# A change to a kernel

A Trainium2 kernel in Tile. Each change is traced through the code before it is run; then its result is given, and at the end why.

## The inputs

From the reference program:

~~~python
D_MODEL = 1024
BATCH = 1
SEQ = 256
DEPTH = 2
CHUNK = 64
Q_BLOCK = 128
D_MIX = D_MODEL
LRU_WIDTH = D_MIX // 2
LRU_BLOCKS = 8
LRU_BLOCK_W = LRU_WIDTH // LRU_BLOCKS
CONV_W = 4
RG_C = 8.0
ATTN_WIDTH = D_MIX - LRU_WIDTH
DIFF_HEADS = 4
DIFF_VDIM = ATTN_WIDTH // DIFF_HEADS
DIFF_DH = DIFF_VDIM // 2
ROPE_THETA = 10000.0
D_IN = 2 * LRU_WIDTH + 3 * ATTN_WIDTH
D_FF = 3 * D_MODEL
N_EXPERTS = 8
TOP_K = 2
N_DENSE = (DEPTH + 1) // 2
N_MOE = DEPTH // 2
EPS = 1e-6
MAX_OFFSET_CHUNKS = 64
kernel_name = 'hybrid_rglru_diffattn_moe_adaln'
~~~

The reference program's inputs, by name, type and shape:

~~~text
x: float32 [1, 256, 1024]
c: float32 [1, 1024]
positions: int32 [1, 256]
ada_w: float32 [2, 1024, 6144]
ada_b: float32 [2, 6144]
ln1_g: float32 [2, 1024]
ln2_g: float32 [2, 1024]
w_in: float32 [2, 1024, 2560]
conv_w: float32 [2, 4, 512]
conv_b: float32 [2, 512]
gate_a_w: float32 [2, 8, 64, 64]
gate_a_b: float32 [2, 512]
gate_x_w: float32 [2, 8, 64, 64]
gate_x_b: float32 [2, 512]
lru_lambda: float32 [2, 512]
lam_q1: float32 [2, 64]
lam_k1: float32 [2, 64]
lam_q2: float32 [2, 64]
lam_k2: float32 [2, 64]
subln_g: float32 [2, 128]
w_out: float32 [2, 1024, 1024]
ffn_w_gate: float32 [1, 1024, 3072]
ffn_w_up: float32 [1, 1024, 3072]
ffn_w_down: float32 [1, 3072, 1024]
moe_router: float32 [1, 1024, 8]
moe_w_gate: float32 [1, 8, 1024, 3072]
moe_w_up: float32 [1, 8, 1024, 3072]
moe_w_down: float32 [1, 8, 3072, 1024]
final_g: float32 [1024]
~~~

## The kernel

This version passes the check below. Parts that the changes do not touch are left out, as marked.

~~~python
import math
from contextlib import ExitStack
import numpy as np
import concourse.bass as bass
import concourse.tile as tile
from concourse import mybir
F32 = mybir.dt.float32
F32R = mybir.dt.float32r
I32 = mybir.dt.int32
U32 = mybir.dt.uint32
AF = mybir.ActivationFunctionType
ALU = mybir.AluOpType
AX = mybir.AxisListType
PSUM = bass.MemoryType.PSUM
P = 128
D = 1024
S = 256
NT = S // P
NK = D // P
L = 2
H = 4
NE = 8
DFF = 3072
NU = DFF // 512
# ... lines 25 to 37 stand in the diff
        self.ctx, self.tc, self.nc, self.a = ctx, tc, tc.nc, a
        ctx.enter_context(tc.manual_schedule())
        self.const = ctx.enter_context(tc.tile_pool(name="const", bufs=1))
        self.rawp = ctx.enter_context(tc.tile_pool(name="rawp", bufs=RAW_BUFS))
        self.whp = ctx.enter_context(tc.tile_pool(name="whp", bufs=SPLIT_BUFS))
        self.wlp = ctx.enter_context(tc.tile_pool(name="wlp", bufs=SPLIT_BUFS))
        self.small = ctx.enter_context(tc.tile_pool(name="small", bufs=2))
        self.more = None
# ... lines 46 to 48 left out
        self.ready = []
        self.later = []
        self.dbg = {}
    def want(self, ap):
        self.stream.append([ap, None])
    def raw_chunk(self, ap):
        pool = self.rawp
        if self.more is not None:
            self.turn = (self.turn + 1) % (RAW_BUFS + MORE_RAW)
            if self.turn < MORE_RAW:
                pool = self.more
        t = pool.tile([P, 4096], F32, tag="raw", name="raw")
        self.nc.sync.dma_start(t, ap)
        return t
    def split_next(self):
# ... lines 64 to 68 left out
        raw = self.stream[c][1][:, h:h + PIECE]
        wh = self.whp.tile([P, PIECE], F32R, tag="wh", name="wh")
        wl = self.wlp.tile([P, PIECE], F32R, tag="wl", name="wl")
        nc.scalar.activation(wh, raw, AF.Copy)
        nc.vector.tensor_tensor(wl, raw, wh.bitcast(F32), op=ALU.subtract)
        for q in range(0, PIECE, 1024):
# ... lines 75 to 83 stand in the diff
        for e in self.later:
            e[0] -= 1
        due = [e for e in self.later if e[0] <= 0]
        self.later = [e for e in self.later if e[0] > 0]
        for e in due:
            e[1]()
# ... lines 90 to 92 left out
    def mm3(self, out, xh, xl, wh, wl, start, stop, w_stationary=False):
# ... lines 94 to 102 left out
    def setup(self, tmp):
        nc, a, const = self.nc, self.a, self.const
        cst = const.tile([P, C_N], F32, name="cst")
        par = const.tile([P, L, Q_N], F32, name="par")
        ccol = const.tile([P, NK], F32, name="ccol")
        self.x = const.tile([P, NT, D], F32, name="x")
        pos = tmp.tile([P, S + NT], I32, name="pos")
        lam = tmp.tile([P, L, 4, 64], F32, name="lam")
        self.rout = const.tile([P, NK, NE], F32, name="rout")
        dma = nc.sync.dma_start
        dma(ccol, a["ccol"])
        self.ahead = [self.raw_chunk(a["ada"][0, 0, 0])]
        dma(cst, a["cst"])
        dma(pos, a["pos"])
        dma(par, a["par"])
        self.ahead.append(self.raw_chunk(a["ada"][0, 0, 1]))
        dma(self.x, a["x"])
        dma(lam, a["lam"])
        self.ahead.append(self.raw_chunk(a["ada"][0, 0, 2]))
        self.load_layer(0)
# ... lines 123 to 138 stand in the diff
        ang = tmp.tile([P, S], F32, tag="ang", name="ang")
        nc.vector.tensor_scalar(ang, posf[:, :S], inv, None, op0=ALU.mult)
        magic = 12582912.0
        self.sincos = self.pre.tile([P, 2, S], F32, name="sincos")
        for i in range(2):
            n = tmp.tile([P, S], F32, tag="nturn", name="nturn")
            nc.vector.tensor_scalar(n, ang, 1.0 / (2 * math.pi), 0.25 * i, op0=ALU.mult, op1=ALU.add)
            nc.vector.tensor_scalar(n, n, magic, None, op0=ALU.add)
            nc.vector.tensor_scalar(n, n, magic, None, op0=ALU.subtract)
            r = tmp.tile([P, S], F32, tag="rang", name="rang")
            c1 = 6.28125
            c2 = float(np.float32(round((2 * math.pi - c1) * 2 ** 20) / 2 ** 20))
            c3 = 2 * math.pi - c1 - c2
            nc.vector.scalar_tensor_tensor(r, n, -c1, ang, op0=ALU.mult, op1=ALU.add)
            nc.vector.scalar_tensor_tensor(r, n, -c2, r, op0=ALU.mult, op1=ALU.add)
            nc.vector.scalar_tensor_tensor(r, n, -c3, r, op0=ALU.mult, op1=ALU.add)
            if i:
                nc.vector.tensor_scalar(r, r, math.pi / 2, None, op0=ALU.add)
            nc.vector.tensor_scalar(r, r, 3.1415925, -3.1415925, op0=ALU.min, op1=ALU.max)
            nc.scalar.activation(self.sincos[:, i, :], r, AF.Sin)
        chi = tmp.tile([P, S + NT], I32, tag="chi", name="chi")
        nc.vector.tensor_scalar(chi, pos, 6, None, op0=ALU.arith_shift_right)
        chf = tmp.tile([P, S + NT], F32, tag="chf", name="chf")
        nc.vector.tensor_copy(chf, chi)
        self.mask = self.pre.tile([P, NT, S], F32, name="mask")
        for t in range(NT):
            nc.vector.tensor_scalar(self.mask[:, t, :], chf[:, :S], chf[:, S + t:S + t + 1], -3e38,
                                    op0=ALU.is_gt, op1=ALU.mult)
        self.nlam = const.tile([P, L], F32, name="nlam")
        pr = tmp.tile([P, L, 2, 64], F32, tag="pr", name="pr")
        nc.vector.tensor_tensor(pr, lam[:, :, 0:4:2, :], lam[:, :, 1:4:2, :], op=ALU.mult)
        dots = tmp.tile([P, L, 2], F32, tag="dots", name="dots")
        nc.vector.tensor_reduce(dots, pr, axis=AX.X, op=ALU.add)
        nc.scalar.activation(dots, dots, AF.Exp)
        nc.vector.tensor_tensor(self.nlam, dots[:, :, 1], dots[:, :, 0], op=ALU.subtract)
        for l in range(L):
            nc.vector.tensor_scalar(self.nlam[:, l:l + 1], self.nlam[:, l:l + 1], -LINIT[l], None, op0=ALU.add)
        lamr = par[:, :, Q_LAM:Q_LAM + 4]
        sp = tmp.tile([P, L, 4], F32, tag="sp", name="sp")
        ab = tmp.tile([P, L, 4], F32, tag="ab", name="ab")
        nc.scalar.activation(ab, lamr, AF.Abs)
        u = tmp.tile([P, L, 4], F32, tag="spu", name="spu")
        nc.scalar.activation(u, ab, AF.Exp, scale=-1.0)
        den = tmp.tile([P, L, 4], F32, tag="spd", name="spd")
        nc.vector.tensor_scalar(den, u, 2.0, None, op0=ALU.add)
        nc.vector.reciprocal(den, den)
        z = tmp.tile([P, L, 4], F32, tag="spz", name="spz")
        nc.vector.tensor_tensor(z, u, den, op=ALU.mult)
        z2 = tmp.tile([P, L, 4], F32, tag="spz2", name="spz2")
        nc.vector.tensor_tensor(z2, z, z, op=ALU.mult)
        acc = tmp.tile([P, L, 4], F32, tag="spacc", name="spacc")
        nc.vector.memset(acc, 2.0 / 17)
        for k in range(7, -1, -1):
            nc.vector.tensor_tensor(acc, acc, z2, op=ALU.mult)
            nc.vector.tensor_scalar(acc, acc, 2.0 / (2 * k + 1), None, op0=ALU.add)
        nc.vector.tensor_tensor(acc, acc, z, op=ALU.mult)
        nc.vector.tensor_scalar(sp, lamr, -1.0, 0.0, op0=ALU.mult, op1=ALU.max)
        nc.vector.tensor_tensor(sp, sp, acc, op=ALU.add)
        self.sp4 = const.tile([P, L, 4], F32, name="sp4")
        self.spm8 = const.tile([P, L, 4], F32, name="spm8")
        nc.vector.tensor_scalar(self.sp4, sp, 4.0, None, op0=ALU.mult)
        nc.vector.tensor_scalar(self.spm8, sp, -8.0, None, op0=ALU.mult)
        self.subg = const.tile([P, L], F32, name="subg")
# ... lines 202 to 204 left out
    def load_layer(self, l):
        nc = self.nc
        self.rows = []
        for g in range(3):
            row = self.pre.tile([P, 512], F32, tag=f"row{g}", name=f"row{g}")
            nc.gpsimd.memset(row, 0.0)
            nc.sync.dma_start(row[0:P:32], self.a["adab"][l, :, g])
            self.rows.append(row)
    def ada(self, l, g, row):
        nc = self.nc
        ps = self.psum.tile([P, 512], F32, tag="ada", name="adaps")
        for i in range(4):
            raw = self.ahead.pop(0) if self.ahead else self.raw_chunk(self.a["ada"][l, g, i])
            raw = raw.rearrange("p (k c) -> p k c", k=2)
# ... lines 219 to 225 stand in the diff
        yield
    def mod_cols(self, row, w, name):
        nc = self.nc
        cp = self.psum.tile([P, 4, 4], F32, tag="tr", name="colps")
        for q in range(4):
            nc.tensor.matmul(cp[:, q, :], lhsT=row[:, q * P:(q + 1) * P], rhs=self.sel, start=True, stop=True)
# ... lines 232 to 245 stand in the diff
        nc.vector.tensor_scalar(v, ss, 1.0 / n, EPS, op0=ALU.mult, op1=ALU.add)
        k = self.small.tile([P, cnt], I32, tag=name + "k", name=name + "k")
        nc.vector.tensor_scalar(k, v.bitcast(I32), 1, None, op0=ALU.arith_shift_right)
        y = self.small.tile([P, cnt], F32, tag=name + "y", name=name + "y")
        nc.vector.tensor_scalar(y.bitcast(I32), k, -1.0, 1597463007.0, op0=ALU.mult, op1=ALU.add)
        u = self.small.tile([P, cnt], F32, tag=name + "u", name=name + "u")
        for _ in range(3):
            nc.vector.tensor_tensor(u, y, y, op=ALU.mult)
            nc.vector.scalar_tensor_tensor(u, u, -0.5, v, op0=ALU.mult, op1=ALU.mult)
            nc.vector.scalar_tensor_tensor(y, u, 1.5, y, op0=ALU.add, op1=ALU.mult)
        return y
    def rstd(self, wide):
        nc = self.nc
        ss = self.small.tile([P, NT], F32, tag="ss", name="ss")
        for t in range(NT):
            nc.scalar.activation(wide("junk"), self.x[:, t, :], AF.Square, accum_out=ss[:, t:t + 1])
        return self.rsqrt(ss, D, NT, "rn")
    def normed(self, wide):
        nc = self.nc
        r = self.rstd(wide)
        xn = [wide("xn") for _ in range(NT)]
# ... lines 267 to 269 left out
    def wide(self, name):
        return self.pre.tile([P, D], F32, tag="xn", name=name, bufs=2)
    def flipped(self, xn):
        out = []
        for b in range(0, NK, 2):
            ps = self.psum.tile([P, 2, S], F32, tag="h", name="hps")
            for i in range(2):
                for t in range(NT):
                    self.nc.tensor.transpose(ps[:, i, t * P:(t + 1) * P], xn[t][:, (b + i) * P:(b + i + 1) * P],
                                             self.ident)
            out.append(ps)
# ... lines 281 to 296 stand in the diff
        if act:
            nc.scalar.activation(hi, src, AF.Copy)
        else:
            nc.vector.tensor_copy(hi, src)
        nc.vector.tensor_tensor(lo, src, hi.bitcast(F32), op=ALU.subtract)
    def gain(self, lng, sc, name):
        g = self.small.tile([P, NK], F32, tag=name, name=name, bufs=1)
        self.nc.vector.scalar_tensor_tensor(g, sc, 1.0, lng, op0=ALU.add, op1=ALU.mult)
        return g
    def proj_T(self, hh, hl, done):
        for half in range(2):
            ps = self.psum.tile([P, 2, S], F32, tag="z", name="zps")
            for m in range(2):
                wh, wl = self.quarter(NK)
                for k in range(NK):
                    self.mm3(ps[:, m, :], hh[:, k, :], hl[:, k, :], wh[:, k, :], wl[:, k, :],
                             k == 0, k == NK - 1, w_stationary=True)
                if m:
                    done(half, ps)
                yield
    def columns(self, ps, xh, xl):
        for g in range(4):
            wh, wl = self.quarter(2)
            for t in range(len(ps)):
                ts = slice(t * P, (t + 1) * P)
                for kk in range(2):
                    k = 2 * g + kk
                    self.mm3(ps[t], xh[:, k, ts], xl[:, k, ts], wh[:, kk, :], wl[:, kk, :], k == 0, k == NK - 1)
# ... lines 325 to 328 left out
                ts = slice(t * P, (t + 1) * P)
                for n in range(2):
                    self.mm3(ps[t][n], xh[:, b, ts], xl[:, b, ts], wh[:, n, :], wl[:, n, :],
                             first and b == 0, last and b == 3)
    def rope(self, za, zb, name):
# ... lines 334 to 346 stand in the diff
        return out
# ... lines 348 to 354 stand in the diff
        nc.scalar.activation(xr[:, 2 * g:2 * g + 2, 3:], zps, AF.Copy)
        for i in (2 * g, 2 * g + 1):
            w = par[:, l, Q_CW + 4 * i:Q_CW + 4 * i + 4]
            nc.scalar.activation(xc[:, i, :], zps[:, i % 2, :], AF.Identity, scale=w[:, 3:4],
                                 bias=par[:, l, Q_CB + i:Q_CB + i + 1])
        for i in (2 * g, 2 * g + 1):
            w = par[:, l, Q_CW + 4 * i:Q_CW + 4 * i + 4]
            for j in range(3):
                nc.vector.scalar_tensor_tensor(xc[:, i, :], xr[:, i, j:j + S], w[:, j:j + 1], xc[:, i, :],
                                               op0=ALU.mult, op1=ALU.add)
    def lru_gates(self, l):
        nc = self.nc
        self.gates = []
        for which, qb in ((0, Q_BA), (1, Q_BX)):
            gt = self.work.tile([P, 4, S], F32, tag=f"gate{which}", name=f"gate{which}")
            for g in range(2):
                ps = self.psum.tile([P, 2, S], F32, tag="s", name="gps")
                for m in range(2):
                    i = 2 * g + m
                    nc.tensor.matmul(ps[:, m, :], lhsT=self.gw[:, which * 4 + i, :], rhs=self.xc[:, i, :],
                                     start=True, stop=True)
                for m in range(2):
                    i = 2 * g + m
                    nc.scalar.activation(gt[:, i, :], ps[:, m, :], AF.Sigmoid,
                                         bias=self.par[:, l, qb + i:qb + i + 1])
            self.gates.append(gt)
    def lru_decay(self, l):
        nc = self.nc
        r, ig = self.gates
        th = self.wide("th").rearrange("p (a b) -> p a b", a=4)
        a0 = self.wide("a0").rearrange("p (a b) -> p a b", a=4)
        self.th, self.a0 = th, a0
        for i in range(4):
            nc.scalar.activation(th[:, i, :], r[:, i, :], AF.Tanh, scale=self.sp4[:, l, i:i + 1])
            nc.scalar.activation(a0[:, i, :], r[:, i, :], AF.Exp, scale=self.spm8[:, l, i:i + 1])
        nc.vector.tensor_tensor(ig, ig, self.xc, op=ALU.mult)
        nc.vector.scalar_tensor_tensor(th, a0, 1.0, th, op0=ALU.add, op1=ALU.mult)
        nc.vector.tensor_scalar(a0, th, -1.0, 1.0, op0=ALU.mult, op1=ALU.add)
        nc.vector.scalar_tensor_tensor(th, th, 2.0, th, op0=ALU.subtract, op1=ALU.mult)
    def lru_scan(self):
        nc = self.nc
        r, ig = self.gates
        nc.scalar.activation(self.th, self.th, AF.Sqrt, scale=-1.0)
        nc.vector.tensor_tensor(ig, ig, self.th, op=ALU.mult)
# ... lines 399 to 414 stand in the diff
            for g in range(2):
                for b in range(2):
                    nc.tensor.matmul(ps[:, g, :], lhsT=qr[rows, b, g, t * P:(t + 1) * P], rhs=kr[rows, b, g, :],
                                     start=(b == 0), stop=(b == 1))
            nc.vector.scalar_tensor_tensor(s[:, c], ps, SCALE, self.mask[:, t:t + 1, :].to_broadcast([P, 2, S]),
                                           op0=ALU.mult, op1=ALU.add)
        mx = self.small.tile([P, 2, 2], F32, tag="mx", name="mx")
        nc.vector.tensor_reduce(mx, s, axis=AX.X, op=ALU.max, negate=True)
        sm = self.small.tile([P, 2, 2], F32, tag="sums", name="sums")
        for c in range(2):
            for g in range(2):
                nc.scalar.activation(s[:, c, g, :], s[:, c, g, :], AF.Exp, bias=mx[:, c, g:g + 1],
                                     accum_out=sm[:, c, g:g + 1])
        rc = self.small.tile([P, 2, 2], F32, tag="rc", name="rc")
        nc.vector.reciprocal(rc, sm)
        nc.vector.tensor_scalar(rc[:, 1], rc[:, 1], self.nlam[:, l:l + 1], None, op0=ALU.mult)
        for g in range(2):
            nc.scalar.activation(s[:, 1, g, :], s[:, 1, g, :], AF.Copy, scale=rc[:, 1, g:g + 1])
            nc.vector.scalar_tensor_tensor(s[:, 0, g, :], s[:, 0, g, :], rc[:, 0, g:g + 1], s[:, 1, g, :],
                                           op0=ALU.mult, op1=ALU.add)
        return s[:, 0]
    def attend(self, hp, s, v, ops):
        nc = self.nc
        tp = self.psum.tile([P, 2, NT, P], F32, tag="tr", name="pT")
# ... lines 439 to 442 left out
        nc.scalar.activation(pT, tp, AF.Copy)
        for g in range(2):
            h = hp + 2 * g
            for j in range(NT):
                nc.tensor.matmul(ops[:, h, :], lhsT=pT[:, g, j, :], rhs=v[:, j, h * P:(h + 1) * P],
                                 start=(j == 0), stop=(j == NT - 1))
# ... lines 449 to 459 stand in the diff
        nc = self.nc
        ts = slice(t * P, (t + 1) * P)
        tp = self.psum.tile([P, H, P], F32, tag="tr", name="oT")
        for h in range(H):
            nc.tensor.transpose(tp[:, h, :], o[:, h, :], self.ident)
        nc.scalar.activation(hi[:, 4:8, ts], tp, AF.Copy, scale=self.subg[:, l:l + 1])
        nc.vector.scalar_tensor_tensor(lo[:, 4:8, ts], tp, self.subg[:, l:l + 1], hi[:, 4:8, ts].bitcast(F32),
                                       op0=ALU.mult, op1=ALU.subtract)
    def out_proj(self, c, ps, hi, lo):
        self.rows_of(ps, hi[:, 4 * c:4 * c + 4], lo[:, 4 * c:4 * c + 4], c == 0, c == 1)
    def residual(self, ps, grow):
        nc = self.nc
# ... lines 472 to 478 stand in the diff
        nc = self.nc
        hh = self.work.tile([P, 4, nt * P], F32R, tag="fh", name="fh", bufs=2)
        hl = self.work.tile([P, 4, nt * P], F32R, tag="fl", name="fl", bufs=2)
        sg = [self.work.tile([P, 512], F32, tag="sg", name="sg", bufs=2) for t in range(nt)]
        gate = [self.psum.tile([P, 512], F32, tag="gu", name="gps") for _ in range(nt)]
        self.columns(gate, xh, xl)
        def act():
            for t in range(nt):
                nc.scalar.activation(sg[t], gate[t], AF.Silu)
        self.after(1, act)
        up = [self.psum.tile([P, 512], F32, tag="gu", name="ups") for _ in range(nt)]
        self.columns(up, xh, xl)
# ... lines 491 to 493 left out
        def flip(t):
            tp = self.psum.tile([P, 4, P], F32, tag="tr", name="hT")
            for b in range(4):
                nc.tensor.transpose(tp[:, b, :], sg[t][:, b * P:(b + 1) * P], self.ident)
            self.after(1, lambda: self.cut(hh[:, :, t * P:(t + 1) * P], hl[:, :, t * P:(t + 1) * P], tp, act=True))
        self.after(1, mul)
        for t in range(nt):
            self.after(3 + t, lambda t=t: flip(t))
        return hh, hl
    def down_unit(self, u, ps, hT):
        self.rows_of(ps, hT[0], hT[1], u == 0, u == NU - 1)
    def want_glu(self, g, u, d):
        order = []
        for i in range(NU + 1):
            if i < NU:
                order += [g[i], u[i]]
            if i > 0:
                order.append(d[i - 1])
        for ap in order:
            self.want(ap)
    def layer_mix(self, l, flipped, fill):
        nc = self.nc
        def run(n):
            for _ in range(n):
                next(fill, None)
        hh, hl = self.modulated_T(flipped, self.gain1, self.shift1)
        got = {}
        def put(name, then=None):
            def done(half, ps):
                got[name, half] = ps
                if then is not None:
                    then(half, ps)
            return done
        def roped(name):
            def then(half, ps):
                if half:
                    def fn():
                        got[name] = self.rope(got[name, 0], got[name, 1], name)
                    self.after(1, fn)
            return then
        def soft(t, hp):
            got["s", t, hp] = self.softmax(l, got["q"], got["k"], hp, t)
        def att(t, hp):
            if hp == 0:
                got["o", t] = self.psum.tile([P, H, P], F32, tag="o", name="ops")
            self.attend(hp, got["s", t, hp], v, got["o", t])
        def norm(t):
            got["on", t] = self.head_norm(got["o", t])
        for _ in self.proj_T(hh, hl, put("q", roped("q"))):
            pass
        self.gw = self.pre.tile([P, 8, P], F32, tag="gw", name="gw")
        nc.sync.dma_start(self.gw, self.a["gw"][l])
        for _ in self.proj_T(hh, hl, put("k", roped("k"))):
# ... lines 547 to 587 stand in the diff
    def first_mod(self, l, k0, setup=()):
        steps = self.ada(l, 0, self.rows[0])
        for _ in setup:
            pass
        xn = self.normed(self.wide)
        for _ in range(k0):
            next(steps)
        flipped = self.flipped(xn)
        for _ in steps:
            pass
        self.shift1 = self.mod_cols(self.rows[0], 0, "shift1")
        sc = self.mod_cols(self.rows[0], 1, "scale1")
        self.gain1 = self.gain(self.par[:, l, Q_LN1:Q_LN1 + NK], sc, "gain1")
        return flipped
    def last_mod(self, l):
        xn = self.normed(self.wide) if l == 0 else None
        for _ in self.ada(l, 2, self.rows[2]):
            pass
        self.shift2 = self.mod_cols(self.rows[1], 1, "shift2")
        sc = self.mod_cols(self.rows[2], 0, "scale2")
# ... lines 608 to 614 stand in the diff
        ps = [[self.psum.tile([P, 512], F32, tag="acc", name="dps") for _ in range(2)] for _ in range(NT)]
        hT = None
        self.second_gate()
        nc.sync.dma_start(self.rout, self.a["rout"])
        for u in range(NU):
            new = self.glu_unit(u, NT, hh, hl)
# ... lines 621 to 625 left out
        self.residual(ps, self.g2)
    def route(self, xn):
        nc, small = self.nc, self.small
        lps = [self.psum.tile([P, NE], F32, tag="gu", name="lps") for _ in range(NT)]
        for b, ps in zip(range(0, NK, 2), self.flipped(xn)):
            hf = self.work.tile([P, 2, S], F32, tag="ef", name="hf", bufs=2)
            for i in range(2):
                g, s = self.gain2[:, b + i:b + i + 1], self.shift2[:, b + i:b + i + 1]
                if i:
                    nc.scalar.activation(hf[:, i, :], ps[:, i, :], AF.Identity, scale=g, bias=s)
                else:
                    nc.vector.tensor_scalar(hf[:, i, :], ps[:, i, :], g, s, op0=ALU.mult, op1=ALU.add)
            for t in range(NT):
                for i in range(2):
                    nc.tensor.matmul(lps[t], lhsT=hf[:, i, t * P:(t + 1) * P], rhs=self.rout[:, b + i, :],
                                     start=(b + i == 0), stop=(b + i == NK - 1))
        gate = self.const.tile([P, NT, NE], F32, tag="gates", name="gates")
        mem = self.const.tile([P, NT, NE], F32, tag="member", name="member")
        for t in range(NT):
# ... lines 645 to 653 left out
            nc.vector.tensor_scalar(e, top[:, 0:2], top[:, 0:1], None, op0=ALU.subtract)
            nc.scalar.activation(e, e, AF.Exp)
            sm = small.tile([P, 1], F32, tag="tops", name="tops")
            nc.vector.tensor_tensor(sm, e[:, 0:1], e[:, 1:2], op=ALU.add)
            nc.vector.reciprocal(sm, sm)
            nc.vector.tensor_scalar(e, e, sm, None, op0=ALU.mult)
# ... lines 660 to 663 left out
            nc.vector.tensor_tensor(mem[:, t, :], m1, m2, op=ALU.add)
            nc.vector.tensor_scalar(m1, m1, e[:, 0:1], None, op0=ALU.mult)
            nc.vector.scalar_tensor_tensor(gate[:, t, :], m2, e[:, 1:2], m1, op0=ALU.mult, op1=ALU.add)
        rk = self.psum.tile([P, NT + 1, NE], F32, tag="tr", name="rk")
# ... lines 668 to 672 left out
        rank = self.const.tile([P, NT, NE], F32, tag="rank", name="rank")
        nc.vector.scalar_tensor_tensor(rank, rk[:, 0:NT, :], 1.0, mem, op0=ALU.add, op1=ALU.mult)
        nc.vector.tensor_scalar(rank, rank, 1.0, None, op0=ALU.subtract)
        cnt = small.tile([P, 1], F32, tag="cnt", name="cnt")
        nc.vector.tensor_reduce(cnt, rk[:, NT, :], axis=AX.X, op=ALU.max)
        self.most = self.const.tile([P, 1], I32, tag="most", name="most")
        nc.vector.tensor_copy(self.most, cnt)
        return rank, gate
    def place(self, rank, e, base, out, dt_cols):
        nc = self.nc
        for t in range(NT):
            if base:
                nc.vector.tensor_scalar(out[:, t, dt_cols], self.iota, float(base), rank[:, t, e:e + 1],
                                        op0=ALU.add, op1=ALU.is_equal)
# ... lines 687 to 689 left out
    def gather_pair(self, e0, rank, xh, xl):
        nc, work = self.nc, self.work
# ... lines 692 to 696 left out
        for j in range(2):
            tp = self.psum.tile([P, NT, P], F32, tag="tr", name="plT")
# ... lines 699 to 701 left out
            nc.scalar.activation(pt, tp, AF.Copy)
            pts.append(pt)
            outs.append((work.tile([P, NK, P], F32R, tag="eh", name="eh", bufs=3),
                         work.tile([P, NK, P], F32R, tag="el", name="el", bufs=3)))
        self.pairs.append((outs, pts))
        for b in range(0, NK, 2):
            ps = self.psum.tile([P, 2, 2 * P], F32, tag="sc", name="gaps")
# ... lines 709 to 714 left out
            for i in range(2):
                nc.scalar.activation(ef[:, i, :], ps[:, i, :], AF.Identity,
                                     scale=self.gain2[:, b + i:b + i + 1], bias=self.shift2[:, b + i:b + i + 1])
            for j in range(2):
                self.cut(outs[j][0][:, b:b + 2, :], outs[j][1][:, b:b + 2, :], ef[:, :, j * P:(j + 1) * P])
            yield
    def scatter(self, e, y, pt, gate):
        nc, work = self.nc, self.work
        parts = []
        for n in range(2):
            ns = slice(n * 512, (n + 1) * 512)
            yf = work.tile([P, 512], F32, tag="yf", name="yf")
            nc.vector.tensor_tensor(yf, y[n], self.g2[:, ns], op=ALU.mult)
            yh = work.tile([P, 512], F32R, tag="yh", name="yh", bufs=2)
            yl = work.tile([P, 512], F32R, tag="yl", name="yl", bufs=2)
            self.cut(yh, yl, yf, act=True)
            parts.append((yh, yl))
            yield
        for n in range(2):
            ns = slice(n * 512, (n + 1) * 512)
            yh, yl = parts[n]
            for t in range(NT):
                ps = self.psum.tile([P, 512], F32, tag="sc", name="scps")
# ... lines 738 to 740 left out
                nc.vector.scalar_tensor_tensor(self.x[:, t, ns], ps, gate[:, t, e:e + 1], self.x[:, t, ns],
                                               op0=ALU.mult, op1=ALU.add)
    def spread(self, first, every, steps):
        def fn():
# ... lines 745 to 748 left out
            self.after(every, fn)
        self.after(first, fn)
    def experts(self):
        nc, a = self.nc, self.a
        xh = self.moe.tile([P, NT, D], F32R, tag="xh", name="xh")
        xl = self.moe.tile([P, NT, D], F32R, tag="xl", name="xl")
        self.work = self.moe
        xn = self.normed(lambda name: self.moe.tile([P, D], F32, tag="eh", name=name, bufs=3))
        for t in range(NT):
            self.cut(xh[:, t, :], xl[:, t, :], xn[t], act=True)
        rank, gate = self.route(xn)
        self.pairs = []
        for _ in self.gather_pair(0, rank, xh, xl):
            pass
        for e in range(NE):
# ... lines 764 to 767 left out
            y = [self.psum.tile([P, 512], F32, tag="y", name="yps") for _ in range(2)]
# ... lines 769 to 786 left out
    def stream_plain(self, e, rank, gate, xh, xl):
        nc, work, a = self.nc, self.work, self.a
        pl = work.tile([P, NT, 2 * P], F32R, tag="pl", name="pl2", bufs=2)[:, :, 0:P]
        self.place(rank, e, P, pl, slice(0, P))
        tp = self.psum.tile([P, NT, P], F32, tag="tr", name="plT2")
# ... lines 792 to 794 left out
        nc.scalar.activation(pt, tp, AF.Copy)
        ef = work.tile([P, NK, P], F32, tag="eh", name="ef2", bufs=3)
        for b in range(0, NK, 4):
            ps = self.psum.tile([P, 4, P], F32, tag="sc", name="gaps2")
# ... lines 799 to 803 left out
            for i in range(4):
                nc.scalar.activation(ef[:, b + i, :], ps[:, i, :], AF.Identity,
                                     scale=self.gain2[:, b + i:b + i + 1], bias=self.shift2[:, b + i:b + i + 1])
        y = [self.psum.tile([P, 512], F32, tag="y", name="yps2") for _ in range(2)]
        for u in range(NU):
            pss = []
            for w in ("mg", "mu"):
                raw = self.raw_chunk(a[w][e, u]).rearrange("p (k c) -> p k c", k=NK)
                ps = self.psum.tile([P, 512], F32, tag="gu", name="gups2")
                for k in range(NK):
                    nc.tensor.matmul(ps, lhsT=ef[:, k, :], rhs=raw[:, k, :], start=(k == 0), stop=(k == NK - 1))
                pss.append(ps)
            s = work.tile([P, 512], F32, tag="sg", name="sg2", bufs=2)
            nc.scalar.activation(s, pss[0], AF.Silu)
            nc.vector.tensor_tensor(s, s, pss[1], op=ALU.mult)
            tp = self.psum.tile([P, 4, P], F32, tag="tr", name="hT2")
# ... lines 820 to 822 left out
            nc.scalar.activation(hT, tp, AF.Copy)
# ... lines 824 to 828 left out
        for _ in self.scatter(e, y, pt, gate):
            pass
    def final(self):
        nc = self.nc
        fg = self.work.tile([P, D], F32, tag="fg", name="fg")
        nc.scalar.dma_start(fg, self.a["final_g"].to_broadcast([P, D]))
        o = self.work.tile([P, NT, D], F32, name="o")
        r = self.rstd(lambda name: self.work.tile([P, D], F32, tag="junk", name=name, bufs=2))
# ... lines 837 to 840 left out
    def build(self):
# ... lines 842 to 853 left out
        ps = self.ctx.enter_context(pool(name="psum", bufs=1, space=PSUM))
        self.psum = Banks(ps, dict(ada=[0], s=[1, 2], z=[3, 4, 5], o=[6], tr=[7], wo=[1, 3, 4, 5], row=[2],
                                   h=[3, 4, 5, 6], gu=[0, 1, 2], acc=[3, 4, 5, 6], y=[3, 4], sc=[5, 6]))
        with pool(name="pre", bufs=1) as self.pre:
            with pool(name="setup", bufs=1) as tmp:
                setup = self.setup(tmp)
                next(setup)
                flipped = self.first_mod(0, 5, setup)
            for l in range(L):
# ... lines 863 to 865 left out
                with pool(name="mix", bufs=1) as self.work:
                    self.layer_mix(l, flipped, self.ada(l, 1, self.rows[1]))
                    xn = self.last_mod(l)
                if l == 0:
                    with pool(name="dense", bufs=1) as self.work:
# ... lines 871 to 877 stand in the diff
class Banks:
    def __init__(self, pool, uses):
        self.pool, self.uses, self.at = pool, uses, {u: 0 for u in uses}
    def tile(self, shape, dtype, tag, name):
        banks = self.uses[tag]
        b = banks[self.at[tag] % len(banks)]
        self.at[tag] += 1
        n = int(np.prod(shape[1:]))
        t = self.pool.tile([P, 512], dtype, tag=f"bank{b}", name=name, bufs=1)[:, :n]
        if len(shape) == 3:
            t = t.rearrange("p (a b) -> p a b", a=shape[1])
        if len(shape) == 4:
            t = t.rearrange("p (a b c) -> p a b c", a=shape[1], b=shape[2])
        return t
def layout(i):
    f = lambda v: np.ascontiguousarray(np.asarray(v))
    r = {}
    W = f(i["ada_w"]).reshape(L, 4, 2, P, 3, 2048)
    r["ada"] = f(W.transpose(0, 4, 1, 3, 2, 5)).reshape(L, 3, 4, P, 4096)
# ... lines 897 to 907 stand in the diff
        out.append(f(w).reshape(L, P, 4096))
    r["win"] = f(np.stack(out, 1))
    rows = lambda w: f(np.moveaxis(w.reshape(w.shape[:-2] + (w.shape[-2] // 512, 4, P, D)), -2, -3)).reshape(
        w.shape[:-2] + (w.shape[-2] // 512, P, 4096))
    colsof = lambda w: f(np.moveaxis(w.reshape(w.shape[:-2] + (NK, P, NU, 512)), (-2, -3, -4), (-4, -3, -2))).reshape(
        w.shape[:-2] + (NU, P, 4096))
    r["wout"] = rows(f(i["w_out"]))
    r["fg"], r["fu"], r["fd"] = colsof(f(i["ffn_w_gate"])[0]), colsof(f(i["ffn_w_up"])[0]), rows(f(i["ffn_w_down"])[0])
    r["mg"], r["mu"], r["md"] = colsof(f(i["moe_w_gate"])[0]), colsof(f(i["moe_w_up"])[0]), rows(f(i["moe_w_down"])[0])
    r["rout"] = f(f(i["moe_router"])[0].reshape(NK, P, NE).transpose(1, 0, 2))
    r["x"] = f(f(i["x"])[0].reshape(NT, P, D).transpose(1, 0, 2))
    r["ccol"] = f(f(i["c"])[0].reshape(NK, P).T)
    pos = f(i["positions"])[0]
    r["pos"] = f(np.concatenate([np.broadcast_to(pos, (P, S)), pos.reshape(NT, P).T], 1))
    lam = np.stack([f(i[n]) for n in ("lam_q1", "lam_k1", "lam_q2", "lam_k2")], 1)
    r["lam"] = f(np.broadcast_to(lam[None], (P,) + lam.shape))
    par = np.zeros((P, L, Q_N), np.float32)
# ... lines 925 to 934 left out
    gw = np.zeros((L, P, 8, P), np.float32)
# ... lines 936 to 938 left out
            for s in range(2):
                gw[:, s * 64:(s + 1) * 64, w * 4 + t, s * 64:(s + 1) * 64] = g[:, 2 * t + s]
    r["gw"] = gw
    cst = np.zeros((P, C_N), np.float32)
    cst[:, C_ID:C_ID + P] = np.eye(P)
# ... lines 944 to 950 stand in the diff
    r["final_g"] = f(i["final_g"]).reshape(1, D)
    return r
def kernel(**inputs):
    import concourse.bacc as bacc
    from concourse.bass_utils import run_bass_kernel_spmd
# ... lines 956 to 959 left out
    aps["out"] = nc.dram_tensor("o_out", (P, NT, D), F32, kind="ExternalOutput").ap()
# ... lines 961 to 963 left out
    o = np.asarray(r.results[0]["o_out"])
    return np.ascontiguousarray(o.transpose(1, 0, 2)).reshape(1, S, D)
~~~

## The check

Each version is built for the chip and then run in the instruction-level simulator with its race detector on. The run must end, and the outputs must be finite and agree with the reference within bounds. A version can fail by a data race, a semaphore race, a deadlock, NaN or inf, wrong values, a read of memory that it has not written, or a refusal by the build. The simulator fills memory that was never written with NaN and refuses most reads of bytes that still belong to an earlier tile. Tile gives a tile its slot at its first write; tiles of one tag take their slots in the order in which the code first writes them, while other ready work may be reordered; a deadlock over slots is found when the kernel is built. The race detector takes semaphore waits and drains, with what follows from them, as order. Queue order serves between TensorE's matmuls and transposes, except in the row-tile case below; on another engine it does not order a compute instruction's write after an earlier compute instruction's read, whatever the distance. It also counts as data races, when nothing orders them, two engines on one PSUM bank and 32-partition quadrant, reads included; two matmuls from different row tiles of one tiling mode into one bank and quadrant; and two Pool instructions in which different Q7 cores both read or both write the same 16 partitions, the cores being counted from each operand's start partition. A wait on an engine's compute instruction covers its earlier compute instructions. Most reads of SBUF or PSUM bytes last written under another tensor's name are refused, padding included.

## Change 1, to the kernel above

~~~diff
--- before.py
+++ after.py
@@ -25,13 +25,13 @@
 EPS = 1e-6
 SCALE = 64 ** -0.5
 LINIT = [0.8 - 0.6 * math.exp(-0.3 * l) for l in range(L)]
-RAW_BUFS = 4
-MORE_RAW = 1
+RAW_BUFS = 5
+MORE_RAW = 0
 PIECE = 1024
 SPLIT_BUFS = 4
 AHEAD = 3
-C_ID, C_TRI, C_IOTA, C_SELB, C_SEL, C_INV = 0, 128, 256, 384, 896, 900
-C_N = 904
+C_ID, C_TRI, C_IOTA, C_SEL, C_INV = 0, 128, 256, 384, 388
+C_N = 392
 Q_LN1, Q_LN2, Q_CW, Q_CB, Q_BA, Q_BX, Q_LAM, Q_SUB, Q_N = 0, 8, 16, 32, 36, 40, 44, 48, 49
 class Kernel:
     def __init__(self, ctx, tc, a):
@@ -75,9 +75,11 @@
             self.ready.append((wh[:, q:q + 1024], wl[:, q:q + 1024]))
     def quarter(self, n):
         self.tick()
+        self.refill()
+        return [w.rearrange("p (a b) -> p a b", a=n) for w in self.ready.pop(0)]
+    def refill(self):
         while len(self.ready) < 1 + AHEAD and self.spos * PIECE < 4096 * len(self.stream):
             self.split_next()
-        return [w.rearrange("p (a b) -> p a b", a=n) for w in self.ready.pop(0)]
     def after(self, n, fn):
         self.later.append([n, fn])
     def tick(self):
@@ -123,16 +125,13 @@
         self.ident = cst[:, C_ID:C_ID + P]
         self.tri = cst[:, C_TRI:C_TRI + P]
         self.iota = cst[:, C_IOTA:C_IOTA + P]
-        self.selb = cst[:, C_SELB:C_SELB + 512].rearrange("p (j m) -> p j m", j=4)
         self.sel = cst[:, C_SEL:C_SEL + 4]
         inv = cst[:, C_INV:C_INV + 1]
         self.par = par
         self.ones = const.tile([P, P], F32, name="ones")
         nc.gpsimd.memset(self.ones, 1.0)
-        sc = const.tile([P, NK], F32, name="sc")
-        nc.scalar.activation(sc, ccol, AF.Silu)
-        self.csil = self.pre.tile([P, NK, 32], F32, name="csil")
-        nc.vector.tensor_copy(self.csil, sc[:, :, None].to_broadcast([P, NK, 32]))
+        self.csil = self.pre.tile([P, NK], F32, name="csil")
+        nc.scalar.activation(self.csil, ccol, AF.Silu)
         yield
         posf = tmp.tile([P, S + NT], F32, tag="posf", name="posf")
         nc.vector.tensor_copy(posf, pos)
@@ -219,7 +218,7 @@
             for kk in range(2):
                 k = 2 * i + kk
                 for j in range(4):
-                    nc.tensor.matmul(ps[32 * j:32 * j + 32, :], lhsT=self.csil[:, k, :],
+                    nc.tensor.matmul(ps[32 * j:32 * j + 32, :], lhsT=self.csil[:, k:k + 1].to_broadcast([P, 32]),
                                      rhs=raw[:, kk, j * 512:(j + 1) * 512], start=(k == 0), stop=(k == NK - 1))
                 yield
         nc.vector.tensor_tensor(row, ps, row, op=ALU.add)
@@ -232,14 +231,12 @@
         cols = self.small.tile([P, 2, 4], F32, tag=name, name=name, bufs=1)
         nc.vector.tensor_copy(cols, cp[:, :, 2 * w:2 * w + 2].rearrange("p q j -> p j q"))
         return cols.rearrange("p j q -> p (j q)")
-    def mod_rows(self, pool, row, w, name):
-        nc = self.nc
-        out = pool.tile([P, D], F32, tag=name, name=name)
+    def mod_rows(self, out, row, w):
+        nc = self.nc
         for jj in range(2):
             gp = self.psum.tile([P, 512], F32, tag="row", name="rowps")
-            nc.tensor.matmul(gp, lhsT=self.selb[:, 2 * w + jj, :], rhs=row, start=True, stop=True)
+            nc.tensor.matmul(gp, lhsT=self.sel[:, 2 * w + jj:2 * w + jj + 1].to_broadcast([P, P]), rhs=row, start=True, stop=True)
             nc.scalar.activation(out[:, jj * 512:(jj + 1) * 512], gp, AF.Copy)
-        return out
     def rsqrt(self, ss, n, cnt, name):
         nc = self.nc
         v = self.small.tile([P, cnt], F32, tag=name + "v", name=name + "v")
@@ -281,16 +278,16 @@
         return out
     def modulated_T(self, flipped, gain, shift):
         nc = self.nc
+        self.refill()
         hh = self.pre.tile([P, NK, S], F32R, tag="hh", name="hh")
         hl = self.pre.tile([P, NK, S], F32R, tag="hl", name="hl")
         for b in range(0, NK, 2):
             ps = flipped[b // 2]
-            hf = self.pre.tile([P, 2, S], F32, tag="hf", name="hf", bufs=2)
+            hf = self.wide("hf")[:, :2 * S].rearrange("p (a b) -> p a b", a=2)
             for i in range(2):
-                g, s = gain[:, b + i:b + i + 1], shift[:, b + i:b + i + 1]
-                nc.scalar.activation(hh[:, b + i, :], ps[:, i, :], AF.Identity, scale=g, bias=s)
-                nc.vector.tensor_scalar(hf[:, i, :], ps[:, i, :], g, s, op0=ALU.mult, op1=ALU.add)
-                nc.vector.tensor_tensor(hl[:, b + i, :], hf[:, i, :], hh[:, b + i, :].bitcast(F32), op=ALU.subtract)
+                nc.scalar.activation(hf[:, i, :], ps[:, i, :], AF.Identity,
+                                     scale=gain[:, b + i:b + i + 1], bias=shift[:, b + i:b + i + 1])
+            self.cut(hh[:, b:b + 2, :], hl[:, b:b + 2, :], hf)
         return hh, hl
     def cut(self, hi, lo, src, act=False):
         nc = self.nc
@@ -334,13 +331,13 @@
         nc = self.nc
         out = self.work.tile([P, 2, 2, S], F32, tag=name, name=name)
         sin, cos = [self.sincos[:, i:i + 1, :].to_broadcast([P, 2, S]) for i in range(2)]
-        t1 = self.work.tile([P, 2, S], F32, tag="rt", name="rt1", bufs=2)
-        t2 = self.work.tile([P, 2, S], F32, tag="rt", name="rt2", bufs=2)
+        t1 = self.work.tile([P, 2, S], F32, tag="rt", name="rt1", bufs=3)
+        t2 = self.work.tile([P, 2, S], F32, tag="rt", name="rt2", bufs=3)
         nc.vector.tensor_tensor(t1, za, cos, op=ALU.mult)
         nc.vector.tensor_tensor(t2, zb, sin, op=ALU.mult)
         nc.vector.tensor_tensor(out[:, 0], t1, t2, op=ALU.subtract)
-        t1 = self.work.tile([P, 2, S], F32, tag="rt", name="rt3", bufs=2)
-        t2 = self.work.tile([P, 2, S], F32, tag="rt", name="rt4", bufs=2)
+        t1 = self.work.tile([P, 2, S], F32, tag="rt", name="rt3", bufs=3)
+        t2 = self.work.tile([P, 2, S], F32, tag="rt", name="rt4", bufs=3)
         nc.vector.tensor_tensor(t1, zb, cos, op=ALU.mult)
         nc.vector.tensor_tensor(t2, za, sin, op=ALU.mult)
         nc.vector.tensor_tensor(out[:, 1], t1, t2, op=ALU.add)
@@ -348,7 +345,7 @@
     def lru_conv(self, l, g, zps):
         nc, par = self.nc, self.par
         if g == 0:
-            self.xr = self.work.tile([P, 4, S + 3], F32, tag="xr", name="xr")
+            self.xr = self.work.tile([P, 4, S + 3], F32, tag="sm", name="xr", bufs=2)
             self.xc = self.work.tile([P, 4, S], F32, tag="xc", name="xc")
             nc.gpsimd.memset(self.xr[:, :, 0:3], 0.0)
         xr, xc = self.xr, self.xc
@@ -399,16 +396,21 @@
         for i in range(4):
             nc.vector.tensor_tensor_scan(r[:, i, :], self.a0[:, i, :], ig[:, i, :], 0.0, op0=ALU.mult,
                                          op1=ALU.add)
-    def lru_out(self, g, yps, hi, lo):
+    def lru_gelu(self, yps):
+        self.gy = []
+        for ps in yps:
+            gy = self.work.tile([P, 2, S], F32, tag="rt", name="gy", bufs=3)
+            self.nc.scalar.activation(gy, ps, AF.Gelu_apprx_tanh)
+            self.gy.append(gy)
+    def lru_out(self, g, hi, lo):
         nc = self.nc
         hs = self.gates[0][:, 2 * g:2 * g + 2, :]
-        gy = self.work.tile([P, 2, S], F32, tag="rt", name="gy", bufs=2)
-        nc.scalar.activation(gy, yps, AF.Gelu_apprx_tanh)
-        nc.vector.tensor_tensor(hs, hs, gy, op=ALU.mult)
+        nc.vector.tensor_tensor(hs, hs, self.gy[g], op=ALU.mult)
         self.cut(hi[:, 2 * g:2 * g + 2, :], lo[:, 2 * g:2 * g + 2, :], hs)
     def softmax(self, l, qr, kr, hp, t):
         nc = self.nc
-        s = self.work.tile([P, 2, 2, S], F32, tag="sm", name="sm", bufs=2)
+        s = self.work.tile([P, 4, S + 3], F32, tag="sm", name="sm", bufs=2)[:, :, 0:S]
+        s = s.rearrange("p (c g) k -> p c g k", c=2)
         for c in range(2):
             ps = self.psum.tile([P, 2, S], F32, tag="s", name="sps")
             rows = slice(32 * (2 * hp + c), 32 * (2 * hp + c) + 32)
@@ -449,11 +451,11 @@
     def head_norm(self, ops):
         nc = self.nc
         ss = self.small.tile([P, H], F32, tag="oss", name="oss")
-        o = self.work.tile([P, H, P], F32, tag="o", name="o", bufs=2)
+        o = self.work.tile([P, H, P], F32, tag="rt", name="o", bufs=3)
         for h in range(H):
             nc.scalar.activation(o[:, h, :], ops[:, h, :], AF.Square, accum_out=ss[:, h:h + 1])
         r = self.rsqrt(ss, P, H, "ro")
-        o = self.work.tile([P, H, P], F32, tag="o", name="o", bufs=2)
+        o = self.work.tile([P, H, P], F32, tag="rt", name="o", bufs=3)
         nc.vector.tensor_tensor(o, ops, r[:, :, None].to_broadcast([P, H, P]), op=ALU.mult)
         return o
     def heads_T(self, l, t, o, hi, lo):
@@ -472,7 +474,7 @@
         for t in range(NT):
             for n in range(2):
                 ns = slice(n * 512, (n + 1) * 512)
-                tmp = self.work.tile([P, 512], F32, tag="sm", name="res", bufs=2)
+                tmp = self.work.tile([P, 512], F32, tag="rt", name="res", bufs=3)
                 nc.vector.tensor_tensor(tmp, ps[t][n], grow[:, ns], op=ALU.mult)
                 nc.vector.tensor_tensor(self.x[:, t, ns], self.x[:, t, ns], tmp, op=ALU.add)
     def glu_unit(self, u, nt, xh, xl):
@@ -547,41 +549,39 @@
             pass
         for _ in self.proj_T(hh, hl, put("x", lambda g, ps: self.after(1, lambda: self.lru_conv(l, g, ps)))):
             pass
+        self.after(2, lambda: self.lru_gates(l))
+        self.after(3, lambda: soft(0, 0))
+        self.after(5, lambda: soft(0, 1))
+        self.after(6, lambda: self.lru_decay(l))
+        self.after(7, self.lru_scan)
+        self.after(8, lambda: self.lru_gelu([got["y", 0], got["y", 1]]))
+        for _ in self.proj_T(hh, hl, put("y")):
+            pass
         vps = [self.psum.tile([P, 512], F32, tag="z", name="vps") for _ in range(NT)]
         v = self.work.tile([P, NT, 512], F32, tag="v", name="v")
-        def copy_v():
-            for t in range(NT):
-                nc.scalar.activation(v[:, t, :], vps[t], AF.Copy)
-        self.after(3, lambda: self.lru_gates(l))
-        self.after(4, lambda: soft(0, 0))
         self.columns(vps, hh, hl)
-        self.after(1, copy_v)
-        self.after(2, lambda: soft(0, 1))
-        self.after(3, lambda: self.lru_decay(l))
-        self.after(4, lambda: att(0, 0))
-        for _ in self.proj_T(hh, hl, put("y")):
-            pass
         mh = self.pre.tile([P, NK, S], F32R, tag="hh", name="mh")
         ml = self.pre.tile([P, NK, S], F32R, tag="hl", name="ml")
+        for t in range(NT):
+            nc.scalar.activation(v[:, t, :], vps[t], AF.Copy)
         self.flush()
+        att(0, 0)
         soft(1, 0)
         att(0, 1)
+        for g in range(2):
+            self.lru_out(g, mh, ml)
+        soft(1, 1)
         norm(0)
         run(2)
-        soft(1, 1)
-        self.lru_scan()
-        run(2)
-        att(1, 0)
-        self.heads_T(l, 0, got["on", 0], mh, ml)
-        run(3)
+        ps = [[self.psum.tile([P, 512], F32, tag="wo", name="wops") for _ in range(2)] for _ in range(NT)]
+        self.after(2, lambda: self.heads_T(l, 0, got["on", 0], mh, ml))
+        self.after(3, lambda: att(1, 0))
+        self.out_proj(0, ps, mh, ml)
         att(1, 1)
-        for g in range(2):
-            self.lru_out(g, got["y", g], mh, ml)
         norm(1)
         run(100)
-        g1 = self.mod_rows(self.pre, self.rows[1], 0, "g1")
-        ps = [[self.psum.tile([P, 512], F32, tag="wo", name="wops") for _ in range(2)] for _ in range(NT)]
-        self.out_proj(0, ps, mh, ml)
+        g1 = self.wide("g1")
+        self.mod_rows(g1, self.rows[1], 0)
         self.heads_T(l, 1, got["on", 1], mh, ml)
         self.out_proj(1, ps, mh, ml)
         self.residual(ps, g1)
@@ -608,7 +608,8 @@
         self.gain2 = self.gain(self.par[:, l, Q_LN2:Q_LN2 + NK], sc, "gain2")
         return xn
     def second_gate(self):
-        self.g2 = self.mod_rows(self.const, self.rows[2], 1, "g2")
+        self.g2 = self.const.tile([P, D], F32, tag="g2", name="g2")
+        self.mod_rows(self.g2, self.rows[2], 1)
     def dense(self, flipped):
         nc = self.nc
         hh, hl = self.modulated_T(flipped, self.gain2, self.shift2)
@@ -871,7 +872,7 @@
                         self.dense(self.flipped(xn))
                 if l == L - 1:
                     self.second_gate()
-        with pool(name="more", bufs=MORE_RAW) as self.more, pool(name="moe", bufs=1) as self.moe:
+        with pool(name="moe", bufs=1) as self.moe:
             self.experts()
         with pool(name="fin", bufs=1) as self.work:
             self.final()
@@ -897,11 +898,11 @@
     r["adab"] = f(f(i["ada_b"]).reshape(L, 3, 4, 512).transpose(0, 2, 1, 3))
     W = f(i["w_in"])
     qk = np.arange(512).reshape(2, 4, 2, 32).transpose(2, 0, 1, 3).ravel()
-    cols = [1024 + qk, 1536 + qk, np.arange(512), 2048 + np.arange(512), 512 + np.arange(512)]
+    cols = [1024 + qk, 1536 + qk, np.arange(512), 512 + np.arange(512), 2048 + np.arange(512)]
     out = []
     for n, c in enumerate(cols):
         w = W[:, :, c].reshape(L, NK, P, 512)
-        if n == 3:
+        if n == 4:
             w = w.transpose(0, 2, 1, 3)
         else:
             w = w.reshape(L, NK, P, 4, P).transpose(0, 2, 3, 1, 4)
@@ -944,7 +945,6 @@
     cst[:, C_TRI:C_TRI + P] = np.triu(np.ones((P, P)), 1)
     cst[:, C_IOTA:C_IOTA + P] = np.arange(P)
     for j in range(4):
-        cst[32 * j, C_SELB + j * P:C_SELB + (j + 1) * P] = 1.0
         cst[32 * j, C_SEL + j] = 1.0
     cst[:, C_INV] = np.tile(10000.0 ** (-np.arange(0, 64, 2) / 64), 4)
     r["cst"] = cst
~~~

### Trace

1. Hunks in order.
- Constants: RAW_BUFS 4→5, MORE_RAW 1→0, `cst` 904→392 columns, SELB removed.
- `quarter`/`refill`: the split loop becomes a method.
- `setup`: `csil` becomes [P, NK].
- `ada`: stationary operand is a broadcast [P,32].
- `mod_rows`: caller's tile, broadcast `sel`.
- `modulated_T`: `refill` first, `hf` in tag "xn", cut through `self.cut`.
- `rope`: tag "rt" at 3 buffers.
- `lru_conv`/`softmax`: `xr` and `sm` share tag "sm", shape [P,4,259].
- `lru_gelu` split off `lru_out`; `o` and `res` join "rt".
- `layer_mix`: y projected before v, gelu at count 8, later steps reordered.
- `g2`/`g1` allocation, "more" pool dropped, `layout` column order.

2. SBUF space in the mix phase. Growth: one raw buffer, 16384 bytes; "rt" 2048; "sm" 2×48 = 96. Savings: `cst` 512×4 = 2048, `sc` 32, `csil` 992, `hf` 4096, `g1` 4096, `xr` 4144, two `o` 4096. In unpadded tile bytes the growth is 18528 and the savings are 19504, so this phase shrinks by a little under 1 KiB. The dense phase lacks the `xr` and `o` savings and grows by about 7 KiB, but its own pool is only `fh`, `fl`, `sg` and `rt`, 26 KiB, against about 40 KiB in mix. In the expert phase the dropped "more" chunk cancels the fifth raw buffer. No overflow is visible.

3. Broadcast operands. `self.csil[:, k:k+1].to_broadcast([P, 32])` has partition step one row and column step 0. The Trainium skill's TensorE page gives the fast weight load a column-step range from -1,023 to 1,024, for non-fp32, so a zero step is not excluded there; dim 0 is untouched. Values: each of the 32 columns equals `csil[:, k]`, as the old copy did. For `sel`, row 32*j holds 1 in column j, so the broadcast of column 2w+jj to 128 equals the old `selb` block. `C_SEL` 384..387 and `C_INV` 388 do not overlap. Same arithmetic.

4. Tag "xn", 2 buffers. `normed` makes two junk and two xn tiles; `flipped` transposes all eight column blocks before `modulated_T`, so the four `hf` tiles reuse slots whose readers are already written. `th` and `a0` follow, last read in `lru_scan` at count 7; `g1` is written after the flush and last read in `residual`, before `last_mod` makes its junk. No later reader sits behind an earlier writer here.

5. Tag "sm", 2 buffers. xr takes slot 0, s(0,0) slot 1, s(0,1) slot 0. The g=1 conv is registered with count 1 and fires at tick 1 of proj y; soft(0,1) fires at tick 5. soft(1,0) needs s(0,0), read by `att(0, 0)` just above it; soft(1,1) needs s(0,1), read by `att(0, 1)` above it. The padding columns 256..258 are sliced off by `[:, :, 0:S]`, so they are never read under a softmax name.

6. Tag "rt", 3 buffers. After both ropes come gy0, gy1, then norm(0)'s two `o` tiles. `lru_out` reads gy0 and gy1 before `norm(0)`. `got["on",0]` is read by heads_T at count 2 inside `out_proj(0)`, before `norm(1)` takes two more; `res` follows heads_T(1). It fits.

7. Layout. Column groups are now q, k, x, y (512+), v (2048+), with `n == 4` transposed for v. The code consumes q, k, x, y, v, with `columns` for v. The order agrees.

8. PSUM banks of tag "z", `z=[3, 4, 5]`, rotated by `self.at`. Layer 0: q halves 3,4; k halves 5,3; x halves 4,5; y halves 3,4; then `vps` gets 5,3. Question: has y half 0 left bank 3 when `vps[1]` is first written? In the old order v took 3,4 and y took 5,3, with `copy_v` at tick 1 of proj y, before y half 1 at its third quarter; that closed. Now the counts must be walked.

9. Ticks after registration. Proj y calls `quarter(NK)` four times: ticks 1 to 4. `self.columns(vps, hh, hl)` calls `quarter(2)` four times: ticks 5 to 8. `self.after(8, ... self.lru_gelu(...))` therefore fires at tick 8, inside the `quarter` for g=3. `columns` at g=0, after tick 5, already runs `self.mm3(ps[t], ...)` for t=0 and t=1. So `vps[1]` is first written three quarters before the only reader of y half 0. Both are `tag="bank3"`, `bufs=1`. The slot is freed only when `nc.scalar.activation(gy, ps, AF.Gelu_apprx_tanh)` has read y half 0.

10. Could ScalarE reach that gelu while TensorE stands at `vps[1]`, g=0? ScalarE is strict FIFO by the Trainium skill. In code order its work between includes splits: tick 5's refill makes four ready pieces, popping g0 and leaving three. At tick 6, after `lru_decay`, refill calls `split_next`, whose `nc.scalar.activation(wh, raw, AF.Copy)` wants a fifth piece with SPLIT_BUFS = 4. That piece reuses g0's slot, which frees only after g0's matmuls, `vps[1]` among them. The cycle: matmul on `vps[1]` → bank 3 release → gelu → split before it on ScalarE → g0's slot release → the matmul on `vps[1]`. The content of the stream after v is in lines left out; `out_proj` consumes more pieces through `rows_of`, so further pieces are expected.

11. Could a reordering save it? The gelu's inputs are ready after proj y, and a free scheduler might hoist it. The kernel enters `tc.manual_schedule()`, and its `after` counts place work by hand, which points to code order. In code order the slot claim itself also precedes its releasing reader. Layer 1 repeats this: ten z tiles shift the start to bank 4, and y half 0 and `vps[1]` are always three apart in a rotation of three.

12. Remaining places. `wo` banks 1,3,4,5 are claimed after the flush, when v is copied, the gelu read and the last score tile consumed. Bank 2 for "row" follows all softmaxes. Bank 6 for `o` of t=1 follows `norm(0)`. `heads_T` writes hi[:, 4:8] while `out_proj(0)` reads hi[:, 0:4]. These hold.

13. Weighing. The one fault found is the bank-3 claim by `vps[1]` ahead of the gelu at count 8. Tile keeps the old tile until its reader is done, so it is a wait cycle rather than overwritten data, found when the kernel is built. The remaining doubt is whether ready work is hoisted past it. The forecast is a deadlock.

Verdict before the run: it deadlocks (chance of passing: 22 in 100).

### Result

The version deadlocked.

~~~text
DeadlockException: Deadlock detected!
Tile row1_2880 (needed by I-2881, InstMemset from kernel.py::209) is waiting for a slot of tag 'row1' (without tag= or offset=, a tile's tag is its name) of pool 'pre' (bufs=1); all of that tag's slots are held by row1_103.
Tile vps_891 (needed by I-930, InstMatmult from kernel.py::102) is waiting for a slot of tag 'bank3' of pool 'psum' (bufs=1); all of that tag's slots are held by zps_716.
Tile wh_952 (needed by I-954, InstActivation from kernel.py::72) is waiting for a slot of tag 'wh' (without tag= or offset=, a tile's tag is its name) of pool 'whp' (bufs=4); all of that tag's slots are held by wh_778, wh_834, wh_862, wh_920.
Tile raw_1276 (needed by I-1277, InstDMACopy from kernel.py::61) is waiting for a slot of tag 'raw' (without tag= or offset=, a tile's tag is its name) of pool 'rawp' (bufs=5); all of that tag's slots are held by raw_1122, raw_1159, raw_1256, raw_1266, raw_950.
If the tiles on a line above must be live at the same time, raise bufs= for their tag or give some of them another tag.
  line 961, in kernel: with tile.TileContext(nc) as tc, ExitStack() as ctx:
~~~

## Trying a fix

Steps 8 to 10 found it: vps_891 waits for bank3, held by zps_716, y half 0, and wh_952 is the split ahead of its gelu. The row1 and raw lines likely follow. The gelu must be issued before the first vps matmul; count 5 suffices, y being finished.

~~~diff
--- before.py
+++ after.py
@@ -555,5 +555,5 @@
         self.after(6, lambda: self.lru_decay(l))
         self.after(7, self.lru_scan)
-        self.after(8, lambda: self.lru_gelu([got["y", 0], got["y", 1]]))
+        self.after(5, lambda: self.lru_gelu([got["y", 0], got["y", 1]]))
         for _ in self.proj_T(hh, hl, put("y")):
             pass
~~~

Tick 5 comes after both y halves are registered and before that quarter's refill and the first vps matmul, so bank 3 in layer 0 and bank 4 in layer 1 have their reader in front. The rope temporaries are finished, so gy0 and gy1 fit in "rt" and last until lru_out. The later reuse of "sm", "rt" and "xn" recounts cleanly. What remains is a raw-slot fault in left-out lines that the first deadlock hid. Chance of passing: 85 in 100.

The patched version passed the check.

The run confirms that the gelu at count 5 removes the wait cycle; the patched version was not run on a chip. The patch cures the fault and keeps the order of projections. It gives up only the gelu's later place, so on ScalarE it now stands ahead of `lru_decay` and the later splits. The try guessed that the row1 and raw lines follow; both went with the single edit. The try also says that the gelu must be issued before the first `vps` matmul, which is more than the messages show: they name `wh_952`, the split of the refill after tick 6, as the ScalarE work that waits. At count 6 the gelu would also stand ahead of that split; that place was not run. The change's other hunks were not tested alone.

## Why change 1 failed

The rule that decides the case comes from the check's text and from `tc.manual_schedule()`: a tile gets its slot at its first write, and tiles of one tag are first written in code order, so where the manual schedule keeps each engine to code order the displaced tile's last reader must not stand behind work that needs the claimant. Before change 1, v took banks 3 and 4 ahead of y's 5 and 3, and `copy_v` at count 1 emptied bank 3 before y half 1 claimed it.

On a chip. The build stops while the instructions are being ordered, so no program exists and nothing reaches a chip.

The trace in hindsight. No doubt of the trace changed the verdict. Steps 8 to 10 decided it and hold. Step 10 left the stream after v open; the waiting `wh` tile shows that further pieces were wanted. Step 11 left open whether the gelu would be hoisted; the result settles that it was not moved ahead of the waiting split on ScalarE. The space sums of step 2 recount to 18528 and 19504 bytes, and the patched version passed with the allocations unchanged.

To carry over. When a change reorders tiles that rotate through a few PSUM banks, or moves the last reader of one, recount which earlier tile each new one displaces. Check that this tile's last reader does not stand behind work that needs the claimant, such as a split that waits for the weight pieces the claimant's matmuls read. Issuing the reader before the claim is a simple way to have that, not the only one.
